# A change to a kernel

A Trainium2 kernel in raw Bass. Each change is traced through the code before it is run; then its result is given, and at the end why.

## The inputs

From the reference program:

~~~python
D_MODEL = 2048
BATCH = 1
SEQ = 512
DEPTH = 1
CTX_LEN = 256
GRID_W = 64
N_DIR = 2
D_MIX = D_MODEL
SSD_WIDTH = D_MIX // 2
GDN_WIDTH = D_MIX - SSD_WIDTH
SSD_HEAD_DIM = 64
SSD_HEADS = SSD_WIDTH // SSD_HEAD_DIM
SSD_GROUPS = 2
SSD_HEADS_PER_GROUP = SSD_HEADS // SSD_GROUPS
SSD_STATE = 128
SSD_CONV_DIM = SSD_WIDTH + 2 * SSD_GROUPS * SSD_STATE
GDN_HEAD_DIM = 128
GDN_HEADS = GDN_WIDTH // GDN_HEAD_DIM
GDN_CONV_DIM = 3 * GDN_WIDTH
CONV_K = 5
CHUNK = 128
EPS = 1e-6
OFF_XBC = D_MIX
OFF_DT = OFF_XBC + SSD_CONV_DIM
OFF_QKV = OFF_DT + N_DIR * SSD_HEADS
OFF_BETA = OFF_QKV + GDN_CONV_DIM
OFF_ALPHA = OFF_BETA + N_DIR * GDN_HEADS
IN_DIM = OFF_ALPHA + N_DIR * GDN_HEADS
DEPTH_2 = 2
N_MEM = 256
W_MEM = D_MODEL // 4
W_CONV = (D_MODEL - W_MEM) // 2
W_DIFF = D_MODEL - W_MEM - W_CONV
W_MIX = W_CONV + W_DIFF + W_MEM
CONV_GROUP_DIM = 128
CONV_GROUPS = W_CONV // CONV_GROUP_DIM
CONV_WIDTH = 3
DIFF_V_DIM = 128
DIFF_HALF_DIM = 64
MEM_HEAD_DIM = 128
def setup_inputs(seed=0):
    out = dict(first_inputs(seed))
    for name, value in second_inputs(seed + 1).items():
        if name != "x":
            out[name + "_2"] = value
    return out
def setup_inputs(seed=0):
    import zlib
    import numpy as np
    out = dict(_drawn_inputs(seed))
    spreads = {}
    factors = {'c_ctx': 3.634,
     'b_ada': 3.205,
     'conv_ssd_b': 5.177,
     'ssd_d': 3.224,
     'ssd_norm_w': 2.763,
     'gdn_norm_w': 4.775,
     'conv_b_2': 6.095,
     'diff_q_norm_g_2': 7.679,
     'diff_k_norm_g_2': 8.0,
     'lambda_k2_2': 5.373,
     'diff_head_norm_g_2': 7.5,
     'mem_norm_g_2': 8.0,
     'mem_q_norm_g_2': 8.0,
     'mem_k_norm_g_2': 8.0}
    for name, (base, spread) in spreads.items():
        noise = np.random.default_rng([zlib.crc32(name.encode()), seed]).standard_normal(out[name].shape)
        drawn = base * np.exp(spread * noise) if base else spread * noise
        out[name] = jnp.asarray(drawn.astype(out[name].dtype))
    for name, factor in factors.items():
        out[name] = (out[name] * factor).astype(out[name].dtype)
    return out
~~~

## The kernel

This version passes the check below. Parts that the changes do not touch are left out, as marked.

~~~python
import numpy as np
import concourse.bass as bass
from concourse import mybir
from contextlib import ExitStack
F32 = mybir.dt.float32
F32R = mybir.dt.float32r
BF16 = mybir.dt.bfloat16
ACT = mybir.ActivationFunctionType
ALU = mybir.AluOpType
AX = mybir.AxisListType
P = 128
D = 2048
KT = D // P
# ... lines 14 to 21 left out
OFF_XBC = D
# ... lines 23 to 31 left out
LAYERS = 2
W_CONV, W_DIFF, W_MEM = 768, 768, 512
IN2 = 4 * W_CONV + 4 * W_DIFF + 2 * W_MEM
MEMTOK = 256
DH, MH = W_DIFF // P, W_MEM // P
# ... lines 37 to 48 left out
    c[:, C_ONES:C_ONES + P] = 1.0
    c[:, C_HALF:C_HALF + P] = (i // 64) == (j // 64)
    c[:, C_CUM:C_CUM + P] = i <= j
    c[:, C_CUM + P:C_CUM + 2 * P] = i >= j
    c[:, C_NEG:C_NEG + P] = np.where(i <= j, 0.0, NEG)
    c[:, C_NEG + P:C_NEG + 2 * P] = np.where(i >= j, 0.0, NEG)
    c[:, C_STRICT:C_STRICT + P] = i < j
    c[:, C_STRICT + P:C_STRICT + 2 * P] = i > j
    for d in range(2):
        for v in range(NLEVEL - 1):
            s = 1 << v
            a, b = (i, j) if d == 0 else (j, i)
            pair = (a // (2 * s) == b // (2 * s)) & ((a // s) % 2 == 1) & ((b // s) % 2 == 0)
            full = np.where(i == j, 1.0, np.where(pair, -1.0, 0.0))
            at = C_LEVEL + (d * (NLEVEL - 1) + v) * HALF
            for r in (slice(0, HALF), slice(HALF, P)):
                c[r, at:at + HALF] = full[r, r]
    m = np.arange(ABIAS)[None, :] - (LAT - P)
    dist = np.abs(m - i).astype(np.float32)
    slopes = np.array([2.0 ** (-8.0 * (h + 1) / DH) for h in range(DH)], np.float32)
    bias = (-slopes[None, :, None] * dist[:, None, :]).astype(np.float32)
    return c, np.ascontiguousarray(bias.reshape(P, DH * ABIAS))
ROWS = [
    [("b_ada", 48), ("pre_norm_w", 16), ("post_norm_w", 16)],
    [("norm_g_2", 32), ("mem_norm_g_2", 32), ("conv_ssd_w", 60), ("gdn_norm_w", 1), ("diff_head_norm_g_2", 2)],
    [("conv_gdn_w", 120), ("ssd_norm_w", 8)],
    [("conv_ssd_b", 12), ("conv_w_2", 36), ("conv_b_2", 12), ("diff_q_norm_g_2", 2),
     ("diff_k_norm_g_2", 2), ("mem_q_norm_g_2", 2), ("mem_k_norm_g_2", 2)],
]
COL = {}
for _t, _rows in enumerate(ROWS):
    _at = 0
    for _name, _n in _rows:
        COL[_name] = _t * P + _at
        _at += _n
NMOD = 2 * KT
COL["mod"] = len(ROWS) * P
NCOL = COL["mod"] + 2 * NMOD
class Phase:
    def __init__(self, nc, name):
        self.nc, self.name, self.ctx, self.sems = nc, name, ExitStack(), []
    def __enter__(self):
        self.ctx.__enter__()
        return self
    def __exit__(self, *a):
        if self.sems:
            self.nc.clear_and_free_semaphores(self.sems)
            self.nc.all_engine_barrier()
        return self.ctx.__exit__(*a)
    def sb(self, name, shape, dt=F32):
        return self.ctx.enter_context(self.nc.sbuf_tensor(f"{self.name}_{name}", shape, dt))
    def pb(self, name, n=512):
        return self.ctx.enter_context(self.nc.psum_tensor(f"{self.name}_{name}", [P, n], F32))
    def sem(self, name):
        self.sems.append(self.nc.alloc_semaphore(f"{self.name}_{name}"))
        return self.sems[-1]
def bc(ap, n, at):
    v = ap.unsqueeze(at)
    shape = list(v.shape)
    shape[at] = n
    return v.to_broadcast(shape)
def front_inputs(inp):
    def blocks(w, n):
        a = np.ascontiguousarray(w).reshape(KT // 2, 2, P, n, 512)
        return a.transpose(3, 0, 2, 1, 4).reshape(n, KT // 2, P, 1024)
    params = np.zeros((P, len(ROWS) * P), np.float32)
    for rows in ROWS:
        for name, n in rows:
            v = inp[name].reshape(-1)
            if name in ("diff_q_norm_g_2", "diff_k_norm_g_2"):
                v = np.concatenate([inp[name], inp[name]], axis=1).reshape(-1)
            params[:, COL[name]:COL[name] + n] = v.reshape(n, P).T
    cT = np.concatenate([inp["c"].reshape(KT, P), inp["c_ctx"].reshape(KT, P)]).T
    return {
        "w_ada": blocks(inp["w_ada"][0], 3 * D // 512),
        "w_kv": np.concatenate([blocks(w, 2 * W_MEM // 512) for w in inp["w_mem_kv_2"]]),
        "xT": np.concatenate([inp["x"][0], inp["ctx"][0]]).T,
        "memT": inp["mem_2"][0].T,
        "params": params,
        "cT": cT,
# ... lines 129 to 145 stand in the diff
    x_load_at = {X_LOAD + 4 * g: g for g in range(4)}
    xsq_at = {XSQ_AT + 2 * k: k for k in range(KT)}
    XVAR_AT = XSQ_AT + 2 * KT + 1
    scale_at = {XVAR_AT + 6 + k: k for k in range(KT)}
    rows_at = {last_of["a", b] + 5: b for b in range(NB) if last_of["a", b] + 5 < NU}
    take_at = {last_of["a", b] + 2: b for b in range(NB) if last_of["a", b] + 2 < NU}
    kv_at = {last_of["k", r] + 2: r for r in range(NK) if last_of["k", r] + 2 < NU}
    with Phase(nc, "front") as ph:
        stage = ph.sb("stage", [P, DEEP, UK, 512])
        whi, wlo = ph.sb("whi", [P, SLOTS, UK, 512], F32R), ph.sb("wlo", [P, SLOTS, UK, 512], F32R)
        cact = ph.sb("cact", [P, 2 * KT])
        cz = ph.sb("cz", [P, KT, 4])
        c4, zero = ph.sb("c4", [P, KT, P], F32R), ph.sb("zero", [P, P])
        rows = ph.sb("rows", [4, 2, 512])
        memT, msq, xsq = ph.sb("memT", [P, KT, MEMTOK]), ph.sb("msq", [P, 2, 4, MEMTOK]), ph.sb("xsq", [P, XBUF, TOK])
        u_hi, u_lo = ph.sb("u_hi", [P, KT, MEMTOK], F32R), ph.sb("u_lo", [P, KT, MEMTOK], F32R)
        mrs, ones = ph.sb("mrs", [P, MEMTOK]), ph.sb("ones", [P, P])
        modc = ph.sb("modc", [P, 2 * 2 * KT])
        acc, pst, kvb = ([ph.pb(f"{n}{j}") for j in range(2)] for n in ("acc", "pst", "kvb"))
        turned, mst = ph.pb("turned"), ph.pb("mst")
        w_loaded = [ph.sem(f"w_loaded{j}") for j in range(DEEP)]
        hi_ready, lo_d, unit_done = (ph.sem(n) for n in ("hi_ready", "lo_d", "unit_done"))
        c_loaded, ones_loaded, cols_loaded, mem_loaded = (ph.sem(n) for n in ("c_loaded", "ones_loaded", "cols_loaded", "mem_loaded"))
        x_loaded = [ph.sem(f"x_loaded{g}") for g in range(4)]
        act_done, c_zeroed, c_rounded, c_ready = (ph.sem(n) for n in ("act_done", "c_zeroed", "c_rounded", "c_ready"))
        m_squared, m_summed, m_var, m_root, m_scaled, m_hi, m_lo = (
            ph.sem(n) for n in ("m_squared", "m_summed", "m_var", "m_root", "m_scaled", "m_hi", "m_lo"))
        x_squared, x_added, x_summed, var_ready, root_ready = (ph.sem(n) for n in ("x_squared", "x_added", "x_summed", "var_ready", "root_ready"))
        row_ready, mod_turned = ph.sem("row_ready"), ph.sem("mod_turned")
        kv_taken = ph.sem("kv_taken")
        def gain(r, kt):
            at = COL["mem_norm_g_2"] + r // 2 * KT + kt
            return cols[:, at:at + 1]
        with nc.Block() as block:
            @block.sync
            def _(sp):
                def store_kv(r):
                    for j in range(2):
                        sp.wait_ge(kv_taken, 2 * r + j + 1)
                        row = r % 2 * 512 + j * 256
                        sp.dma_start(dr.mkvT[r // 2][row:row + 256, :].rearrange("(m p) t -> p m t", p=P),
# ... lines 187 to 196 stand in the diff
                        sp.dma_start(ident[:], dr.consts[:, C_ID:C_ID + P]).then_inc(ones_loaded, 16)
                        sp.dma_start(ones[:], dr.consts[:, C_ONES:C_ONES + P]).then_inc(ones_loaded, 16)
                        sp.dma_start(cols[:, 0:len(ROWS) * P], dr.params).then_inc(cols_loaded, 16)
                    if i == MEM_LOAD:
                        sp.dma_start(memT[:], dr.memT.rearrange("(k p) t -> p k t", p=P)).then_inc(mem_loaded, 16)
                    if i in x_load_at:
                        g = x_load_at[i]
                        sp.dma_start(x_sb[:, 4 * g:4 * g + 4, :], dr.xT.rearrange("(k p) t -> p k t", p=P)[:, 4 * g:4 * g + 4, :]).then_inc(x_loaded[g], 16)
                    if i - DEEP in kv_at and kv_at[i - DEEP] < NK - 1:
                        store_kv(kv_at[i - DEEP])
                for i, (t, h) in enumerate(unit_order()[:W_DEEP]):
                    sp.dma_start(unit_stage[:, i, :, :].rearrange("p k n -> p (k n)"), dr.in_units[t, h]).then_inc(unit_loaded[i], 16)
                store_kv(NK - 1)
            @block.tensor
            def _(pe):
                pe.wait_ge(c_zeroed, 1)
                pe.wait_ge(c_rounded, 1)
                def turn_rows(b):
                    pe.wait_ge(row_ready, b + 1)
                    for m in range(4):
                        at = (4 * b + m) * 4
                        mm = pe.transpose(turned[:, at:at + 4], rows[:, b % 2, m * P:(m + 1) * P], ident[0:4, 0:4])
                    mm.then_inc(mod_turned, 1)
                for i, (kind, b, u) in enumerate(seq):
# ... lines 221 to 227 stand in the diff
                                               start=(u == k == 0), stop=(u == UN - 1 and k == UK - 1))
                        else:
                            pe.wait_ge(c_ready, 1)
                            pe.wait_ge(lo_d, split_no[i] + 1)
                            for k in range(UK):
                                for n, w in enumerate((whi, wlo)):
                                    mm = pe.matmul(acc[b % 2][:], c4[:, 2 * u + k, :], w[:, split_no[i] % SLOTS, k, :],
                                                   start=(u == k == n == 0), stop=(u == UN - 1 and k == UK - 1 and n == 1))
                    else:
                        if u == 0:
                            if b == 0:
                                pe.wait_ge(m_lo, 4)
                            else:
                                pe.wait_ge(kv_taken, 2 * b)
                        pe.wait_ge(lo_d, split_no[i] + 1)
                        for k in range(UK):
                            kt = 2 * u + k
                            for m in range(4):
                                for n, (w, ut) in enumerate(((whi, u_hi), (whi, u_lo), (wlo, u_hi))):
                                    mm = pe.matmul(kvb[m // 2][:, m % 2 * 256:(m % 2 + 1) * 256], w[:, split_no[i] % SLOTS, k, m * P:(m + 1) * P], ut[:, kt, :],
                                                   start=(kt == n == 0 and m % 2 == 0), stop=(kt == KT - 1 and n == 2), skip_group_check=True)
                    mm.then_inc(unit_done, 1)
                    if i == 2:
                        pe.wait_ge(ones_loaded, 32)
                    if i in rows_at:
                        turn_rows(rows_at[i])
                    if i in msq_at:
                        q = msq_at[i]
                        pe.wait_ge(m_squared, q + 1)
                        for k in range(4):
                            mm = pe.matmul(mst[:, 0:MEMTOK], ones[:], msq[:, q % 2, k, :], start=(q == k == 0), stop=(q == k == 3))
                        mm.then_inc(m_summed, 1)
                    if i == XVAR_AT - 1:
                        pe.wait_ge(x_added, KT)
                        pe.matmul(pst[0][:], ones[:], xsq[:, (KT - 1) % XBUF, 0:LAT], start=True, stop=True)
                        pe.matmul(pst[1][:, 0:CTX], ones[:], xsq[:, (KT - 1) % XBUF, LAT:TOK], start=True, stop=True).then_inc(x_summed, 1)
                for b in range(NB):
                    if b not in rows_at.values():
                        turn_rows(b)
            @block.scalar
            def _(act):
                act.wait_ge(c_loaded, 16)
                act.activation(cact[:], cact[:], ACT.Silu).then_inc(act_done, 1)
                act.wait_ge(act_done, 1)
                act.activation(c_lat[:], cact[:, 0:KT], ACT.Copy)
                act.wait_ge(c_zeroed, 1)
# ... lines 274 to 280 stand in the diff
                            act.wait_ge(unit_done, split[j - SLOTS] + 1)
                        if kind == "a":
                            act.activation(whi[:, j % SLOTS, :, :], stage[:, i % DEEP, :, :], ACT.Copy).then_inc(hi_ready, 1)
                        else:
                            if b == u == 0:
                                act.wait_ge(cols_loaded, 16)
                            for k in range(UK):
                                op = act.activation(whi[:, j % SLOTS, k, :], stage[:, i % DEEP, k, :], ACT.Copy, scale=gain(b, 2 * u + k))
                            op.then_inc(hi_ready, 1)
                    if i in msq_at:
                        q = msq_at[i]
                        act.wait_ge(mem_loaded, 16)
                        if q >= 2:
                            act.wait_ge(m_summed, q - 1)
                        act.activation(msq[:, q % 2, :, :], memT[:, 4 * q:4 * q + 4, :], ACT.Square).then_inc(m_squared, 1)
                    if i == MVAR_AT + 1:
                        act.wait_ge(m_var, 1)
                        act.activation(mrs[:], mrs[:], ACT.Sqrt).then_inc(m_root, 1)
                    if i - 1 in mhi_at:
                        q = mhi_at[i - 1]
                        act.wait_ge(m_scaled, q + 1)
                        act.activation(u_hi[:, 4 * q:4 * q + 4, :], memT[:, 4 * q:4 * q + 4, :], ACT.Copy).then_inc(m_hi, 1)
                    if i in xsq_at:
                        k = xsq_at[i]
                        act.wait_ge(x_loaded[k // 4], 16)
                        if k >= XBUF:
                            act.wait_ge(x_added, k - XBUF + 2)
                        act.activation(xsq[:, k % XBUF, :], x_sb[:, k, :], ACT.Square).then_inc(x_squared, 1)
                    if i == XVAR_AT + 2:
                        act.wait_ge(var_ready, 1)
                        act.activation(rs[:], rs[:], ACT.Sqrt).then_inc(root_ready, 1)
            @block.vector
            def _(dve):
                dve.memset(zero[:], 0.0)
                dve.memset(cz[:], 0.0)
                dve.drain()
                dve.tensor_copy(c4[:], bc(zero[:], KT, 1))
                dve.drain().then_inc(c_zeroed, 1)
                dve.wait_ge(c_rounded, 1)
                dve.tensor_tensor(c4[:, :, 2:4].rearrange("p k v -> p v k"), cact[:].rearrange("p (v k) -> p v k", v=2),
                                  c4[:, :, 0:2].rearrange("p k v -> p v k").bitcast(F32), ALU.subtract).then_inc(c_ready, 1)
                def take(b):
                    dve.wait_ge(unit_done, last_of["a", b] + 1)
                    if b >= 2:
                        dve.wait_ge(mod_turned, b - 1)
                    dve.tensor_copy(rows[:, b % 2, :], acc[b % 2][0:4, :]).then_inc(row_ready, 1)
                def take_kv(r):
                    dve.wait_ge(unit_done, last_of["k", r] + 1)
                    for j in range(2):
                        if r:
# ... lines 331 to 337 stand in the diff
                            for k in range(UK):
                                op = dve.scalar_tensor_tensor(out=wlo[:, j % SLOTS, k, :], in0=stage[:, i % DEEP, k, :], scalar=gain(b, 2 * u + k),
                                                              in1=whi[:, j % SLOTS, k, :].bitcast(F32), op0=ALU.mult, op1=ALU.subtract)
                        else:
                            op = dve.tensor_tensor(wlo[:, j % SLOTS, :, :], stage[:, i % DEEP, :, :], whi[:, j % SLOTS, :, :].bitcast(F32), ALU.subtract)
                        op.then_inc(lo_d, 1)
                    if i == MVAR_AT:
                        dve.wait_ge(m_summed, 4)
                        dve.tensor_scalar(mrs[:], mst[:, 0:MEMTOK], 1.0 / D, EPS, ALU.mult, ALU.add).then_inc(m_var, 1)
                    if i == MHI_AT:
                        dve.wait_ge(m_root, 1)
                        dve.reciprocal(mrs[:], mrs[:])
                        dve.drain()
                    if i in mhi_at:
                        q = mhi_at[i]
                        dve.tensor_tensor(memT[:, 4 * q:4 * q + 4, :], memT[:, 4 * q:4 * q + 4, :], bc(mrs[:], 4, 1), ALU.mult).then_inc(m_scaled, 1)
                    if i - 1 in mhi_at:
                        q = mhi_at[i - 1]
                        dve.wait_ge(m_hi, q + 1)
                        dve.tensor_tensor(u_lo[:, 4 * q:4 * q + 4, :], memT[:, 4 * q:4 * q + 4, :], u_hi[:, 4 * q:4 * q + 4, :].bitcast(F32), ALU.subtract)\
                            .then_inc(m_lo, 1)
                    if i - 2 in xsq_at:
                        k = xsq_at[i - 2]
                        dve.wait_ge(x_squared, k + 1)
                        if k:
                            dve.tensor_tensor(xsq[:, k % XBUF, :], xsq[:, k % XBUF, :], xsq[:, (k - 1) % XBUF, :], ALU.add)
                        dve.drain().then_inc(x_added, 1)
                    if i == XVAR_AT:
                        dve.wait_ge(x_summed, 1)
                        for n, w in enumerate((LAT, CTX)):
                            op = dve.tensor_scalar(rs[:, LAT * n:LAT * n + w], pst[n][:, 0:w], 1.0 / D, EPS, ALU.mult, ALU.add)
                        op.then_inc(var_ready, 1)
                    if i == XVAR_AT + 4:
                        dve.wait_ge(root_ready, 1)
                        dve.reciprocal(rs[:], rs[:])
                        dve.drain()
                    if i in scale_at:
                        k = scale_at[i]
                        dve.tensor_tensor(x_sb[:, k, :], x_sb[:, k, :], rs[:], ALU.mult)
                    if i in take_at:
                        take(take_at[i])
                    if i in kv_at:
                        take_kv(kv_at[i])
                for b in range(NB):
                    if b not in take_at.values():
                        take(b)
                dve.wait_ge(cols_loaded, 16)
                dve.wait_ge(mod_turned, NB)
                parts = turned[:, 0:4 * 2 * KT].rearrange("p (n h v) -> p h v n", h=2, v=2)
                dve.tensor_copy(modc[:].rearrange("p (v n) -> p v n", v=2), parts[:, 0, :, :])
                dve.drain()
                b0, m0 = COL["b_ada"], COL["mod"]
                dve.tensor_tensor(modc[:].rearrange("p (v n) -> p v n", v=2), modc[:].rearrange("p (v n) -> p v n", v=2), parts[:, 1, :, :], ALU.add)
                dve.drain()
                dve.tensor_tensor(cols[:, m0:m0 + 2 * NMOD].rearrange("p (v n) -> p v n", v=2),
                                  modc[:].rearrange("p (v n) -> p v n", v=2), bc(cols[:, b0:b0 + NMOD], 2, 1), ALU.add)
                for r in range(NK):
                    if r not in kv_at.values():
                        take_kv(r)
Q_NA, Q_EA, Q_ETOT, Q_DT, Q_DTEND = range(5)
Q_BETA, Q_NEA, Q_BEND = Q_DT, Q_DT, Q_DTEND
NQ = 5
W_UK = 4
W_U = KT // W_UK
W_DEEP, W_LEAD = 5, 3
W_TILES = [("s", 0), ("B", 0), ("C", 0)] + [("x", n) for n in range(4)] + [("k", n) for n in range(8)] + [("B", 1), ("C", 1)] \
    + [("z", n) for n in range(4)] + [("x", n) for n in range(4, 8)] + [("v", n) for n in range(8)] + [("q", n) for n in range(2)] \
    + [("z", n) for n in range(4, 8)] + [("q", n) for n in range(2, 8)] + [("z", n) for n in range(8, 16)]
def in_units(w_in):
    w = np.ascontiguousarray(w_in[0])
    start = {"B": OFF_XBC + SSD_W, "C": OFF_XBC + SSD_W + SSD_G * SSD_N, "x": OFF_XBC,
             "q": OFF_QKV, "k": OFF_QKV + GDN_W, "v": OFF_QKV + 2 * GDN_W, "z": 0}
    out = np.zeros((len(W_TILES), W_U, P, W_UK * P), np.float32)
    for t, (kind, n) in enumerate(W_TILES):
        if kind == "s":
            cut = np.zeros((D, P), np.float32)
            cut[:, 0:BETA0] = w[:, OFF_DT:OFF_DT + BETA0]
            cut[:, BETA0:NSMALL] = w[:, OFF_BETA:OFF_BETA + NSMALL - BETA0]
        else:
            cut = w[:, start[kind] + n * P:start[kind] + (n + 1) * P]
# ... lines 418 to 423 left out
def project_and_scan(nc, dr, cols, c_lat, x, stage, w_loaded, wg, kv_stored, tq, ident):
    UK, DEEP, SLOTS, OB = W_UK, W_DEEP, 4, 3
# ... lines 426 to 428 left out
    LEAD = W_LEAD
    seq = unit_order()
    NU = len(seq)
# ... lines 432 to 475 left out
    for q in range(D // 512):
        for kt in range(KT):
            gate_at[free.pop(0)] = (q, kt)
        gate_stored_at[max(gate_at) + 1 + DEEP] = q
        free = free[2:]
    gate_load_at = {i + DEEP - 1: q * KT + kt for i, (q, kt) in gate_at.items()}
    with Phase(nc, "proj") as ph:
# ... lines 483 to 511 left out
        def banks(t):
            if t == LEAD - 1:
                return s1, s2
            n = (t + 1) % 2 if t < LEAD else t % 2
            return lat[n], ctx[n]
        def user_before(t):
            return t - LEAD if t < LEAD + 2 else t - 2
        hi_ready, lo_ready, unit_done = ph.sem("hi_ready"), ph.sem("lo_ready"), ph.sem("unit_done")
# ... lines 520 to 555 left out
        def wait_target(eng, t):
# ... lines 557 to 562 left out
            elif kind == "z" and n < 8:
# ... lines 564 to 566 left out
            elif ob_no[t] >= OB:
# ... lines 568 to 573 left out
        with nc.Block() as block:
            @block.sync
            def _(sp):
# ... lines 577 to 587 left out
                def load_gate(j):
                    if j == 0:
                        for n in range(2):
                            sp.wait_ge(kv_stored[n], 16 * LAYERS * 2 * W_MEM // 512)
# ... lines 592 to 594 left out
                    sp.dma_start(wg[:, j % 2, :], dr.w_ada[2 * D // 512 + q, kt // 2, :, kt % 2 * 512:(kt % 2 + 1) * 512]).then_inc(g_loaded[j % 2], 16)
                for i in range(NU + TAIL):
                    if DEEP <= i < NU:
                        sp.wait_ge(lo_ready, i - DEEP + 1)
                        sp.dma_start(stage[:, i % DEEP, :, :].rearrange("p k n -> p (k n)"), dr.in_units[seq[i][0], seq[i][1]])\
                            .then_inc(w_loaded[i % DEEP], 16)
# ... lines 601 to 641 left out
                sp.wait_ge(g_stored, 16 * D // 512)
# ... lines 643 to 685 left out
            def _(pe):
                def start_unit(i):
                    t, hu = seq[i]
                    if hu == 0 and t >= LEAD:
# ... lines 690 to 695 left out
                def products(i, k):
                    t, hu = seq[i]
                    kt = hu * UK + k
                    if t < LEAD:
# ... lines 700 to 753 left out
                def decay(i):
                    if i == 17:
                        pe.wait_ge(dec_d, 3)
                        pe.wait_ge(taps_done, conv_no[LEAD - 1] + 1)
# ... lines 758 to 784 left out
                for n in range(LEAD):
                    start_unit(n)
                for k in range(UK):
                    for n in range(LEAD):
                        mm = products(n, k)
                        if k == UK - 1:
                            mm.then_inc(unit_done, 1)
                for i in range(LEAD, NU):
# ... lines 793 to 795 left out
                    mm.then_inc(unit_done, 1)
                    between(i)
            @block.scalar
            def _(act):
                def split(i):
                    act.wait_ge(w_loaded[i % DEEP], 16 * (i // DEEP + 1))
                    if i >= SLOTS:
                        act.wait_ge(unit_done, i - SLOTS + 1)
                    act.activation(whi[:, i % SLOTS, :, :], stage[:, i % DEEP, :, :], ACT.Copy).then_inc(hi_ready, 1)
# ... lines 805 to 813 left out
                def evacuate(t):
                    kind, n = W_TILES[t]
                    act.wait_ge(unit_done, last[t] + 1)
# ... lines 817 to 864 left out
                split(0)
                round_u(0)
                split(1)
                split(2)
                move_u(1)
                for i in range(LEAD, LEAD * W_U):
                    split(i)
# ... lines 872 to 876 left out
                for i in range(LEAD * W_U, NU + TAIL):
                    if i < NU:
                        split(i)
# ... lines 880 to 898 left out
            def _(dve):
                def split(i):
                    dve.wait_ge(hi_ready, i + 1)
                    dve.tensor_tensor(wlo[:, i % SLOTS, :, :], stage[:, i % DEEP, :, :], whi[:, i % SLOTS, :, :].bitcast(F32), ALU.subtract)\
# ... lines 903 to 1037 left out
                split(0)
                left_u(0)
                split(1)
                split(2)
                for i in range(LEAD, LEAD * W_U):
                    split(i)
# ... lines 1044 to 1046 left out
                for i in range(LEAD * W_U, NU + TAIL):
                    if i < NU:
                        split(i)
# ... lines 1050 to 1078 left out
def gdn(nc, dr, cols, tq, ident, ring, ring_loaded):
# ... lines 1080 to 1086 left out
    SLOTS = range(1, LV)
# ... lines 1088 to 1131 left out
    with Phase(nc, "gdn") as ph:
# ... lines 1133 to 1200 left out
        with nc.Block() as block:
# ... lines 1202 to 1317 left out
            def _(pe):
# ... lines 1319 to 1432 left out
                for s in range(STEPS):
                    for v in SLOTS:
# ... lines 1435 to 1437 left out
                        elif s:
# ... lines 1439 to 1458 left out
            def _(act):
# ... lines 1460 to 1605 left out
                for s in range(STEPS):
                    i, t = split_step(s)
                    for v in SLOTS:
                        if v >= 2:
                            evacuate(1, s, v - 1)
                        elif s:
# ... lines 1612 to 1640 left out
            def _(dve):
# ... lines 1642 to 1706 left out
                def weighted_at(s, t, v):
# ... lines 1708 to 1710 left out
                    elif v < NS:
# ... lines 1712 to 1850 left out
for _t in range(LEAD_TILES, len(TILES)):
    if _t == N_IN:
        UNITS += [(_t, 0), (_t + 1, 0), (_t, 1), (_t + 1, 1)]
    elif _t != N_IN + 1:
        UNITS += [(_t, 0), (_t, 1)]
NU = len(UNITS)
U_OUT = 2 * N_IN
UK = KT // 2
RING = 4
FIRST_COL = {"x": 0, "b": W_CONV, "c": 2 * W_CONV, "s": 3 * W_CONV}
FIRST_COL |= {kind: 4 * W_CONV + n * W_DIFF for n, kind in enumerate("qkvg")}
FIRST_COL |= {"mq": 4 * W_CONV + 4 * W_DIFF, "mg": 4 * W_CONV + 4 * W_DIFF + W_MEM}
def y_slot(kind, n):
    return {"d": 0, "m": DH, "c": DH + MH}[kind] + n
Y_ROWS = np.concatenate([np.arange(W_CONV, D), np.arange(W_CONV)])
def weight_units(w_in, w_out):
    out = np.empty((LAYERS, NU, P, UK * P), w_in.dtype)
    for l in range(LAYERS):
# ... lines 1869 to 1886 left out
def layers(nc, dr, cols, c_lat, ident, rs, x, x_rs, ring, ring_loaded):
    NQ_ALL = LAYERS * NU
    NG = D // 512
# ... lines 1890 to 1894 left out
    DEEP, SLOTS, LEAD = RING, 4, 3
# ... lines 1896 to 1904 left out
    for l in range(LAYERS):
# ... lines 1906 to 1912 left out
    for l in range(LAYERS):
# ... lines 1914 to 1918 left out
        if l < LAYERS - 1:
# ... lines 1920 to 1930 left out
    for l in range(LAYERS):
# ... lines 1932 to 1940 left out
    score_at = {NU * l + HEAD_AT[h] + 7 + b: (l, h, b) for l in range(LAYERS) for h in range(DH) for b in range(LCH)}
    mscore_at = {NU * l + HEAD_AT[m] + 12: (l, m) for l in range(LAYERS) for m in range(MH)}
    pv_at = {NU * l + HEAD_AT[h] + 10 + b: (l, h, b) for l in range(LAYERS) for h in range(DH) for b in range(LCH)}
    mpv_at = {NU * l + HEAD_AT[m] + 15 + g: (l, m, g) for l in range(LAYERS) for m in range(MH) for g in range(2)}
    y_at = {NU * l + HEAD_AT[h] + 16: (l, h) for l in range(LAYERS) for h in range(DH)}
    alibi_at = {NU * l + HEAD_AT[h] + 12: l * DH + h + 1 for l in range(LAYERS) for h in range(DH)}
    my_at = {NU * l + HEAD_AT[m] + 17: (l, m) for l in range(LAYERS) for m in range(MH)}
    with Phase(nc, "lay") as ph:
        stage = ring[:].rearrange("p (d k n) -> p d k n", d=DEEP, k=UK)
# ... lines 1950 to 1976 left out
        sums, msums = ph.sb("sums", [P, LAYERS * DH * LCH, 2]), ph.sb("msums", [P, LAYERS * MH, LCH])
        lamv, lamp = ph.sb("lamv", [P, 4, LAYERS * DIFF_HALF]), ph.sb("lamp", [P, 2, LAYERS * DIFF_HALF])
        lam, neglam = ph.sb("lam", [P, 2 * LAYERS]), ph.sb("neglam", [P, LAYERS])
        gain, eps = ph.sb("gain", [P, LAYERS]), ph.sb("eps", [P, 3])
# ... lines 1981 to 1983 left out
        hi_ready, lo_ready, unit_done = ph.sem("hi_ready"), ph.sem("lo_ready"), ph.sem("unit_done")
# ... lines 1985 to 2003 left out
        eps_of = {"q": (1.0, 0), "k": (1.0 / DIFF_HALF, 1), "mq": (1.0, 2), "mk": (1.0 / P, 1), "y": (1.0 / P, 1), "x": (1.0 / D, 1)}
# ... lines 2005 to 2018 left out
        with nc.Block() as block:
            @block.sync
            def _(sp):
# ... lines 2022 to 2024 left out
                def load_out_unit(g):
                    sp.wait_ge(lo_ready, g - DEEP + 1)
                    sp.dma_start(stage[:, g % DEEP, :, :].rearrange("p k n -> p (k n)"), dr.out_units[g]).then_inc(w_loaded[g % DEEP], 16)
# ... lines 2028 to 2032 left out
                for g in range(NX):
                    if g + DEEP < NX:
                        load_out_unit(g + DEEP)
                for i in range(NQ_ALL):
                    sp.wait_ge(lo_ready, NX + i - DEEP + 1)
                    sp.dma_start(stage[:, i % DEEP, :, :].rearrange("p k n -> p (k n)"), dr.units[i // NU, i % NU]).then_inc(w_loaded[i % DEEP], 16)
            @block.gpsimd
            def _(pool):
# ... lines 2041 to 2069 left out
                for i in range(NQ_ALL + 1):
                    l, j = divmod(i, NU)
                    if i in alibi_at and alibi_at[i] < LAYERS * DH:
# ... lines 2073 to 2081 left out
                    if l < LAYERS:
# ... lines 2083 to 2085 left out
                        if j == U_OUT + 2 and l + 1 < LAYERS:
                            pool.wait_ge(conv_done, CT * (l + 1))
                            load_memory(l + 1)
                    for tl, t in evac_at.get(i, ()):
                        if TILES[t][0] == "o":
                            n = TILES[t][1]
                            pool.wait_ge(added, KT * tl + n + 1)
                            dst = dr.x2T if tl < LAYERS - 1 else dr.out
# ... lines 2094 to 2096 left out
                pool.wait_ge(x_stored, 16 * KT * LAYERS)
            @block.tensor
            def _(pe):
                def first_use(l, t):
# ... lines 2101 to 2108 left out
                    elif l:
# ... lines 2110 to 2122 left out
                def lead(l):
# ... lines 2124 to 2126 left out
                    for part in range(KT // LEAD_K):
                        i = NU * l + 2 * part
                        pe.wait_ge(lo_ready, NX + i + 2)
                        for k in range(LEAD_K):
                            kt = part * LEAD_K + k
                            pe.wait_ge(u_left, 2 * KT * l + kt + 1)
                            for t in range(LEAD_TILES):
# ... lines 2134 to 2136 left out
                                if k == LEAD_K - 1 and t % 2:
                                    mm.then_inc(unit_done, 1)
# ... lines 2139 to 2206 left out
                def scores(l, h, b):
                    blk = (l * DH + h) * LCH + b
                    if b == 0:
# ... lines 2210 to 2214 left out
                        elif h - 1 < MH:
# ... lines 2216 to 2261 left out
                for part in (0, 2):
                    pe.wait_ge(lo_ready, part + 2)
                    for k in range(UK):
                        for n in range(2):
                            mm = out_products(part + n, k, True)
                            if k == UK - 1:
                                mm.then_inc(unit_done, 1)
                for g in range(4, NX):
# ... lines 2270 to 2275 left out
                    mm.then_inc(unit_done, 1)
# ... lines 2277 to 2279 left out
                for l in range(LAYERS):
# ... lines 2281 to 2285 left out
                    while j < NU:
                        i = NU * l + j
                        if UNITS[j] == (N_IN, 0):
                            for part in (i, i + 2):
                                for n in range(2):
                                    start_unit(part + n)
                                for k in range(UK):
                                    for n in range(2):
                                        mm = products(part + n, k, True)
                                        if k == UK - 1:
                                            mm.then_inc(unit_done, 1)
# ... lines 2297 to 2303 left out
                        mm.then_inc(unit_done, 1)
# ... lines 2305 to 2307 left out
            def _(act):
                def split(i):
                    g = NX + i
                    act.wait_ge(w_loaded[g % DEEP], 16 * (g // DEEP + 1))
                    if g >= SLOTS:
                        act.wait_ge(unit_done, g - SLOTS + 1)
                    act.activation(whi[:, g % SLOTS, :, :], stage[:, g % DEEP, :, :], ACT.Copy).then_inc(hi_ready, 1)
# ... lines 2315 to 2317 left out
                def take_out(n):
                    act.wait_ge(unit_done, O_LAST[n] + 1)
# ... lines 2320 to 2332 left out
                def evacuate(l, t):
# ... lines 2334 to 2338 left out
                    if kind == "v":
                        act.wait_ge(unit_done, NX + NU * l + LAST[t] + 1)
# ... lines 2341 to 2345 left out
                    if kind in ("g", "mg"):
                        act.wait_ge(unit_done, NX + NU * l + LAST[t] + 1)
                        if kind == "mg":
                            act.wait_ge(my_done, l * MH + n)
                        elif l * DH + n >= 2:
                            act.wait_ge(y_done, l * DH + n - 1)
                        act.activation(gate[:, n % 2, :] if kind == "g" else mgate, src, ACT.Silu).then_inc(tile_a, 1)
                    if kind == "c":
                        act.wait_ge(unit_done, NX + NU * l + LAST[t] + 1)
# ... lines 2355 to 2358 left out
                    if kind == "s":
                        act.wait_ge(unit_done, NX + NU * l + LAST[t] + 1)
                        act.wait_ge(conv_done, CT * l + n)
                        act.activation(sbuf, src, ACT.Silu).then_inc(tile_a, 1)
                    if kind == "o" and l < LAYERS - 1:
# ... lines 2364 to 2407 left out
                def round_u(c, ks):
                    l = c // 2
                    for k in ks:
                        if c % 2 == 0:
                            act.wait_ge(u_made, KT * l + k + 1)
                            src = four[:, k % 4, :]
                            if k == 0:
                                act.wait_ge(unit_done, NX + NU * l)
                        else:
                            if k < DH:
                                act.wait_ge(y_done, l * DH + k + 1)
                            elif k < DH + MH:
# ... lines 2420 to 2422 left out
                            act.wait_ge(unit_done, NX + NU * l + (U_OUT - 1 if k < UK else U_OUT))
# ... lines 2424 to 2426 left out
                split(0 - NX)
                split(1 - NX)
                for k in range(6):
                    round_y(k)
                split(2 - NX)
                split(3 - NX)
                for k in range(6, KT):
                    round_y(k)
                for g in range(1, NX):
                    split(g + LEAD - NX)
# ... lines 2437 to 2443 left out
                act.activation(o_rs, nb[:], ACT.Ln, bias=eps[:, 1:2], scale=1.0 / D).then_inc(o_logged, 1)
                act.wait_ge(o_logged, 1)
                act.activation(o_rs, o_rs, ACT.Exp, scale=-0.5).then_inc(o_rs_ready, 1)
                split(LEAD)
# ... lines 2448 to 2451 left out
                for k in range(KT):
                    round_u(0, [k])
                    for j in LEAD_SPLITS.get(k, ()):
                        if j > LEAD:
                            split(j)
                for i in range(NQ_ALL + 1):
# ... lines 2458 to 2480 left out
                    if j == 0 and 0 < l < LAYERS:
                        for k in range(KT):
                            round_u(2 * l, [k])
                            for n in LEAD_SPLITS.get(k, ()):
                                split(i + n)
                    if j + LEAD >= LEAD_UNITS and i + LEAD < NQ_ALL:
                        split(i + LEAD)
# ... lines 2488 to 2494 left out
                    if l < LAYERS:
# ... lines 2496 to 2500 left out
            def _(dve):
                def split(i):
                    g = NX + i
                    dve.wait_ge(hi_ready, g + 1)
                    dve.tensor_tensor(wlo[:, g % SLOTS, :, :], stage[:, g % DEEP, :, :], whi[:, g % SLOTS, :, :].bitcast(F32), ALU.subtract)\
# ... lines 2506 to 2535 left out
                def make_var():
# ... lines 2537 to 2542 left out
                    dve.scalar_tensor_tensor(out=var, in0=var, scalar=2.0 / D, in1=o_rs, op0=ALU.mult, op1=ALU.mult)
# ... lines 2544 to 2552 left out
                def evacuate(l, t):
# ... lines 2554 to 2556 left out
                    if kind == "q":
                        dve.wait_ge(unit_done, done)
# ... lines 2559 to 2563 left out
                    if kind == "k":
                        dve.wait_ge(unit_done, done)
# ... lines 2566 to 2570 left out
                    if kind == "mq":
                        dve.wait_ge(unit_done, done)
                        dve.wait_ge(m_scored, 2 * (l * MH + n))
                        dve.tensor_scalar(mqs, src, cols[:, COL["mem_q_norm_g_2"] + l:COL["mem_q_norm_g_2"] + l + 1], None, ALU.mult).then_inc(tile_d, 1)
                    if kind == "x":
                        dve.wait_ge(unit_done, done)
# ... lines 2577 to 2589 left out
                    if kind == "b":
                        dve.wait_ge(unit_done, done)
# ... lines 2592 to 2594 left out
                    if kind == "o":
                        dve.wait_ge(unit_done, done)
# ... lines 2597 to 2680 left out
                split(0 - NX)
                split(1 - NX)
                for k in range(6):
                    left_of_y(k)
                split(2 - NX)
                split(3 - NX)
# ... lines 2687 to 2691 left out
                for g in range(1, NX):
                    split(g + LEAD - NX)
# ... lines 2694 to 2702 left out
                split(LEAD)
                add_out(1)
                dve.wait_ge(x_rs_ready, 1)
                for k in range(KT + 1):
# ... lines 2707 to 2710 left out
                    for j in LEAD_SPLITS.get(k, ()):
                        if j > LEAD:
                            split(j)
                for i in range(NQ_ALL + 1):
# ... lines 2715 to 2721 left out
                    for e in norm_at.get(i - 1, ()):
                        if to_inv[e]:
                            scale(e)
                        elif norms[e][2] < KT - 1:
                            add_square_of_x(e)
                    if i == NU:
                        dve.wait_ge(rs_ready, 1)
                        for k in range(KT + 1):
                            make_u(1, [k])
                            for n in LEAD_SPLITS.get(k, ()):
                                split(i + n)
                    if j + LEAD >= LEAD_UNITS and i + LEAD < NQ_ALL:
                        split(i + LEAD)
# ... lines 2735 to 2740 left out
                    if i == 5:
# ... lines 2742 to 2745 left out
                        dve.tensor_reduce(lam[:], lamp[:].rearrange("p n (l e) -> p (n l) e", l=LAYERS), AX.X, ALU.add).then_inc(lam_sum, 1)
                    if i == 6:
                        dve.wait_ge(lam_exp, 1)
                        dve.tensor_tensor(neglam[:], lam[:, LAYERS:2 * LAYERS], lam[:, 0:LAYERS], ALU.subtract)
                        dve.drain()
                        for n in range(LAYERS):
# ... lines 2752 to 2756 left out
                    if l < LAYERS:
# ... lines 2758 to 2763 left out
SCRATCH = {"zT": (D, LAT),
           "qT": (GDN_W, LAT), "kvT": (2 * GDN_W, TOK), "arow": (NSMALL, TOK), "yT": (D, LAT), "x1T": (D, LAT), "x2T": (D, LAT),
           "mkvT": (LAYERS, 2 * W_MEM, MEMTOK), "gate_sums": (D // 512, P, 512)}
# ... lines 2767 to 2787 left out
def kernel(**inputs):
# ... lines 2789 to 2804 left out
    dr["out"] = nc.dram_tensor("out_0_dram", (D, LAT), F32, kind="ExternalOutput").ap()
    program(nc, _types.SimpleNamespace(**dr))
    out = _run(nc, [arrays], core_ids=[0]).results[0]["out_0_dram"]
    return np.ascontiguousarray(out.reshape(D, LAT).T).reshape(1, LAT, D)
~~~

## The check

Each version is built for the chip and then run in the instruction-level simulator with its race detector on. The run must end, and the outputs must be finite and agree with the reference within bounds. A version can fail by a data race, a semaphore race, a deadlock, NaN or inf, wrong values, a read of memory that it has not written, or a refusal by the build. The simulator fills memory that was never written with NaN and refuses most reads of bytes that still belong to an earlier tile.

## Change 1, to the kernel above

~~~diff
--- before.py
+++ after.py
@@ -129,17 +129,17 @@
     }
 def front(nc, dr, cols, c_lat, ident, x_sb, rs, unit_stage, unit_loaded, obuf, kv_stored):
     UK, UN, DEEP, SLOTS = 2, KT // 2, 6, 4
-    NB, NK, LEAD = 2 * D // 512, LAYERS * 2 * W_MEM // 512, 26
-    EVEN, LATE = "kakakakakakakakaaaa", "kakakakakakkk"
+    NB, NK, LEAD = 2 * D // 512, LAYERS * 2 * W_MEM // 512, 24
+    EVEN, LATE = "kakakakakakakakaaaa", "kakaakakaakakkk"
     units = {"a": iter([("a", b, u) for b in range(NB) for u in range(UN)]), "k": iter([("k", r, u) for r in range(NK) for u in range(UN)])}
     seq = [next(units[kind]) for kind in "a" * LEAD + (NK - 1) * EVEN + LATE]
     NU = len(seq)
     assert NU == (NB + NK) * UN
-    PLAIN, XBUF = 2 * UN, 3
-    split = [i for i in range(NU) if i >= PLAIN]
+    PLAIN, XBUF = [i for i in range(1, LEAD, 2) if i % UN != UN - 1], 3
+    split = [i for i in range(NU) if i not in PLAIN]
     split_no = {i: j for j, i in enumerate(split)}
     last_of = {(kind, b): i for i, (kind, b, u) in enumerate(seq) if u == UN - 1}
-    MEM_LOAD, MSQ_AT, MVAR_AT, MHI_AT = 1, 11, 16, 18
+    MEM_LOAD, MSQ_AT, MVAR_AT, MHI_AT = 1, 8, 13, 15
     X_LOAD, XSQ_AT = 18, 31
     msq_at = {MSQ_AT + q: q for q in range(4)}
     mhi_at = {MHI_AT + 2 * q: q for q in range(4)}
@@ -187,10 +187,10 @@
                                      obuf[:, j, :].rearrange("p (m t) -> p m t", m=2)).then_inc(kv_stored[j], 16)
                 sp.dma_start(cact[:], dr.cT).then_inc(c_loaded, 16)
                 for i, (kind, b, u) in enumerate(seq):
-                    if i >= DEEP + PLAIN:
+                    if i - DEEP in PLAIN:
+                        sp.wait_ge(unit_done, i - DEEP + 1)
+                    elif i >= DEEP:
                         sp.wait_ge(lo_d, split_no[i - DEEP] + 1)
-                    elif i >= DEEP:
-                        sp.wait_ge(unit_done, i - DEEP + 1)
                     src = dr.w_ada[b, u] if kind == "a" else dr.w_kv[b, u]
                     sp.dma_start(stage[:, i % DEEP, :, :].rearrange("p k n -> p (k n)"), src).then_inc(w_loaded[i % DEEP], 16)
                     if i == 1:
@@ -221,7 +221,7 @@
                     if kind == "a":
                         if u == 0 and b >= 2:
                             pe.wait_ge(row_ready, b - 1)
-                        if i < PLAIN:
+                        if i in PLAIN:
                             pe.wait_ge(w_loaded[i % DEEP], 16 * (i // DEEP + 1))
                             for k in range(UK):
                                 mm = pe.matmul(acc[b % 2][0:4, :], cz[:, 2 * u + k, :], stage[:, i % DEEP, k, :],
@@ -274,7 +274,7 @@
                 act.activation(cz[:, :, 0:2].rearrange("p k v -> p v k"), cact[:].rearrange("p (v k) -> p v k", v=2), ACT.Copy)
                 act.activation(c4[:, :, 0:2].rearrange("p k v -> p v k"), cact[:].rearrange("p (v k) -> p v k", v=2), ACT.Copy).then_inc(c_rounded, 1)
                 for i, (kind, b, u) in enumerate(seq):
-                    if i >= PLAIN:
+                    if i not in PLAIN:
                         j = split_no[i]
                         act.wait_ge(w_loaded[i % DEEP], 16 * (i // DEEP + 1))
                         if j >= SLOTS:
@@ -331,7 +331,7 @@
                             dve.wait_ge(kv_stored[j], 16 * r)
                         dve.tensor_copy(obuf[:, j, :], kvb[j][:]).then_inc(kv_taken, 1)
                 for i, (kind, b, u) in enumerate(seq):
-                    if i >= PLAIN:
+                    if i not in PLAIN:
                         j = split_no[i]
                         dve.wait_ge(hi_ready, j + 1)
                         if kind == "k":
~~~

### Trace

1. The hunks, in order.
- Constants: `LEAD` 26→24 and a new `LATE`; `PLAIN` becomes a list of odd units; `split` follows from it; `MSQ_AT, MVAR_AT, MHI_AT` go from 11, 16, 18 to 8, 13, 15. Touches `seq`, `split_no`, `last_of` and every `*_at` map.
- Sync: the wait before refilling `stage[i % 6]` picks `unit_done` or `lo_d` by membership in `PLAIN`.
- Tensor: `i in PLAIN` picks the fp32 path, which writes `acc[b % 2][0:4, :]`.
- Scalar: `i not in PLAIN` gates the write of `whi`.
- Vector: the same gate for `wlo`.

2. Counts. KT=16, UN=8, NB=8, NK=4, so 64 a-units and 32 k-units are needed. `EVEN` holds 8 k and 11 a; three of them give 24 k and 33 a. With 24 leading a's, `LATE` has to supply 8 k and 7 a. The two a's removed from the lead are the two put back into `LATE`, so the length is 24+57+15=96 and `assert NU == (NB + NK) * UN` holds.

3. The set. Odd i below 24 with i % 8 != 7 gives `PLAIN` = 1, 3, 5, 9, 11, 13, 17, 19, 21. All are a-units, with b = i // 8 and u = 1, 3 or 5. `split` begins 0, 2, 4, 6, 7, 8, 10, 12, 14, 15, 16, 18, 20, 22, 23, 24. Each use of `split_no[...]` lies behind the complement test or in PE's k branch, and no k-unit is in `PLAIN`, so no lookup misses a key.

4. Stage refill. At i=6, i-DEEP=0 is split: wait `lo_d` >= 1. At i=7, unit 1 is plain: wait `unit_done` >= 2. At i=13, unit 7 is split number 4: `lo_d` >= 5. At i=27, unit 21 is plain: `unit_done` >= 22. At i=95, unit 89 is split. For i<6, i-DEEP is negative, not in the list, and fails `elif i >= DEEP`. ScalarE's read of a split stage precedes `hi_ready`, which VectorE waits on before the subtraction that increments `lo_d`; PE's read of a plain stage precedes `unit_done`. Each `w_loaded` has one DMA outstanding, because the next refill waits for the previous consumer. The Trainium skill's DMA page asks for one semaphore per in-flight slot, and that still holds.

5. Slots of `whi` and `wlo`. Split 4 (unit 7) waits `unit_done` >= `split[0]+1` = 1; split 5 (unit 8) waits >= 3; split 15 (unit 24) waits >= 21, since split[11]=18 gives 19 and that is the correct value for slot 3.

6. Correction to step 5: split[15-4] = split[11] = 18, so the wait is `unit_done` >= 19. Unit 18 was the last reader of slot 3, so the wait covers it. `wlo` is covered through `hi_ready`.

7. Is a mixed accumulation group numerically sound? Block b=0 now has full-width F32R products at u=0, 2, 4, 6, 7 and 4-row fp32 products at u=1, 3, 5. The split path's `start=(u == k == n == 0)` fires at unit 0 over all 128 partitions of the bank. Plain `start=(u == k == 0)` is never true at u=1, 3, 5, so no second clear occurs. u=7 is excluded from `PLAIN`, so `stop` also falls on the full-width product.
The Trainium skill's PSUM page says that a matmul without `first_mm` adds where the bit is set, and that bits belong to quadrant × column. The first full-width product sets them in quadrant 0 for all 512 columns, so rows 0:4 accumulate. Rows 4:127 are never read: `take` reads `acc[b % 2][0:4, :]`.

8. Do the row meanings agree? In `c4`, columns 0:2 hold rounded c and 2:4 the remainder. In `cz`, columns 0:2 hold c and 2:4 stay zero from `dve.memset(cz[:], 0.0)`. The final add of `parts[:, 0]` and `parts[:, 1]` therefore yields c·w for both kinds. A plain unit contributes c·w in rows 0:2 and zero in 2:4; a split unit contributes hi·(whi+wlo) and rest·(whi+wlo). The sum is complete.

9. Is `c4` ready for unit 0, which is now split? PE waits `c_ready` in that branch. VectorE raises it after `c_rounded`, before its unit loop; ScalarE raises `c_rounded` before its loop and needs only `c_loaded` and `c_zeroed`. There is no cycle. `cz` at unit 1 is covered by PE's opening `c_zeroed` and `c_rounded` waits, as ScalarE is a strict FIFO and writes `cz` before the incrementing op.

10. Memory norm. Squares run at i=8..11. At i=10 ScalarE waits `m_summed` >= 1, which PE raises after unit 8; unit 8 needs only its split, issued earlier. At i=11 it needs 2, raised after plain unit 9. `ones` is guarded by PE's wait at i=2, and `memT` by `mem_loaded`, issued at i=1.
VectorE at 13 waits `m_summed` >= 4, from PE after unit 11. ScalarE at 14 waits `m_var`; VectorE at 15 waits `m_root`, takes the reciprocal and drains. Units 13 and 11 being plain remove no wait that these need.

11. Scaling at 15, 17, 19, 21; rounding and remainder at 16, 18, 20, 22. ScalarE at 16 first splits unit 16, then waits `m_scaled` >= 1. VectorE at 16 first waits `hi_ready` for unit 16, then `m_hi` >= 1. No circular wait. Rewriting `memT` at 15 follows all four squares, because `m_summed` >= 4 implies them. `m_lo` reaches 4 at VectorE trip 22; the first k-unit is now 24 and PE waits for it there. `gain` is guarded by `cols_loaded` on ScalarE, and VectorE reaches it through `hi_ready`.

12. Block ends. last a: 7, 15, 23, then 39. Takes run at 9, 17, 25, 41; row turns at 12, 20, 28, 44. Unit 16 (b=2) waits `row_ready` >= 1 from trip 9. Take(2) at 25 waits `mod_turned` >= 1 from PE trip 12. `acc` banks alternate, so VectorE's read never shares a bank with the writes of the next block; b+2 waits for the take.

13. Key-value blocks. k lasts: 38, 57, 76, 95. Takes at 40, 59, 78 and after the loop. The next k firsts are 43, 62 and 81, each waiting `kv_taken` of 2, 4, 6. Stores are issued at sync trips 46, 65, 84, and VectorE's `kv_stored` wait of 16 at trip 59 needs only the store at 46, whose own refill wait is `lo_d` of unit 40. The last store is after the loop. The final a, with three k's behind it, is unit 92: take at 94, turn after the loop.

14. The x path. `X_LOAD` and `XSQ_AT` are unchanged; squares occupy 31..61, additions 33..63, PE sums at 63 and VectorE consumes at 64. PE trip 63 needs only VectorE trip 63, which does not wait on that sum.

15. Operand legality. No new buffer appears; the plain instruction has the same shapes and dtypes, and only its neighbours in the bank change. The Trainium skill does not say that a group may not mix output heights or fp32 with float32r operands; what the builder and the simulator make of it is the remaining uncertainty. The start region contains the 4 rows, and no second start meets an open group.

16. Weighing. No fault was found. The riskiest new access is the 4-row accumulate into a bank opened by the 128-row product, closed by `i % UN != UN - 1` together with u=0 being even, which leaves both start and stop to split units. The expected result is a pass.

Verdict before the run: it passes the check (chance of passing: 85 in 100).

### Result

The version passed the check.

## Why change 1 passed

A near version read memory that it had not written, or went out of bounds:

~~~text
RuntimeError: Attempt to read data for psum tensor front_acc0 (id: 1) accessed memory that's partially uninitialized
~~~

From that version to this one:

~~~diff
--- before.py
+++ after.py
@@ -136,5 +136,5 @@
     NU = len(seq)
     assert NU == (NB + NK) * UN
-    PLAIN, XBUF = range(0, LEAD, 2), 3
+    PLAIN, XBUF = [i for i in range(1, LEAD, 2) if i % UN != UN - 1], 3
     split = [i for i in range(NU) if i not in PLAIN]
     split_no = {i: j for j, i in enumerate(split)}
~~~

The easiest place to break was the `acc` accumulation group, which now mixes 4-row fp32 products from `cz` with 128-row products from `c4`. In `PLAIN = [i for i in range(1, LEAD, 2) if i % UN != UN - 1]` the u=0 of every block in the lead is even and so split. Its `start=(u == k == n == 0)` product writes all 128 rows and 512 columns of the bank, and the 4-row products at u=1, 3, 5 only add in rows 0:4. Excluding u=7 leaves `stop` on a full-height product too.

The near version had `range(0, LEAD, 2)`, so unit 0 was plain and started the group in `acc[b % 2][0:4, :]` alone. Unit 1 was split and, with `start` false, accumulated over 128 rows, of which rows 4 to 127 had never been written. That matches the message for `front_acc0`; the instruction is likely that first split product, as the message names none.

The deciding rule, that an accumulate counts as a read of its output where the written-bit is set and it adds, is inferred from the message, which speaks of a read of `front_acc0` and names no instruction. The PSUM page gives add or overwrite by written-bits and no refusal. `take` reads only rows 0:4, so on a chip the near version's other rows would probably be unused rubbish (not run). Refill, slot and memory-norm waits follow `split_no` and the shifted constants consistently.

The trace in hindsight. The forecast was right. Step 7 decided it: the first full-height product opens the bank over all 128 partitions before any 4-row product, and u=7 keeps `stop` on a full-height one. The near version's message bears this out.

Step 5 is false at "split 15 (unit 24) waits >= 21, since split[11]=18 gives 19 and that is the correct value for slot 3": `act.wait_ge(unit_done, split[j - SLOTS] + 1)` gives 19, as step 6 corrects. Step 1 is false at "every `*_at` map": `x_load_at`, `xsq_at` and `scale_at` follow from `X_LOAD` and `XSQ_AT`, which do not change, as step 14 says of the x path.

The pass settles step 15's doubt about the builder and the simulator accepting mixed heights and dtypes in one group; that doubt was the only point left to unseen behaviour. It settles nothing about the chip.

To carry over. When a change mixes products of different heights in one PSUM accumulation group, check that the first product with `start` covers every row that a later accumulating product touches, including rows that nobody reads afterwards.
